# A change to a kernel

A Trainium2 kernel in raw Bass. Each change is traced through the code before it is run; then its result is given, and at the end why.

## The inputs

From the reference program:

~~~python
D_MODEL = 1024
BATCH = 1
SEQ = 512
DEPTH = 1
MEM_LEN = 256
POOL_WINDOWS = (2, 4, 8, 16)
POOL_GROUPS = 4
POOL_GROUP_DIM = D_MODEL // 8
POOL_DIM = POOL_GROUPS * POOL_GROUP_DIM
MLA_HEADS = 8
QK_NOPE_DIM = 128
QK_ROPE_DIM = 64
V_HEAD_DIM = 128
Q_LORA_RANK = 384
KV_LORA_RANK = 256
MLA_V_DIM = MLA_HEADS * V_HEAD_DIM
ROPE_THETA = 10000.0
Q_BLOCK = 128
XATTN_HEADS = 4
XATTN_HEAD_DIM = 128
XATTN_DIM = XATTN_HEADS * XATTN_HEAD_DIM
N_BRANCHES = 3
IN_SPLIT_SIZES = (POOL_DIM, Q_LORA_RANK, KV_LORA_RANK, QK_ROPE_DIM, XATTN_DIM, N_BRANCHES * D_MODEL)
D_IN = sum(IN_SPLIT_SIZES)
N_GROUPS = 4
EXPERTS_PER_GROUP = 8
N_EXPERTS = N_GROUPS * EXPERTS_PER_GROUP
TOP_K = 2
D_EXPERT = D_MODEL // 4
MOE_BLOCK = 128
RMS_EPS = 1e-6
NEG_INF = -1e30
DEPTH_2 = 2
HEAD_DIM = 64
A_Q_HEADS = 8
A_KV_HEADS = 2
WINDOW = 128
B_HEADS = 8
WIN_ROWS = 8
WIN_COLS = 16
QCOLS = 16
KCOLS = QCOLS + WIN_COLS
C_Q_HEADS = 8
C_KV_HEADS = 2
A_Q = A_Q_HEADS * HEAD_DIM
BRANCH_WIDTH = A_Q
def setup_inputs(seed=0):
    out = dict(first_inputs(seed))
    for name, value in second_inputs(seed + 1).items():
        if name != "x":
            out[name + "_2"] = value
    return out
def setup_inputs(seed=0):
    import zlib
    import numpy as np
    out = dict(_drawn_inputs(seed))
    spreads = {}
    factors = {'gate_b': 3.481,
     'q_norm_g': 3.494,
     'mem_norm_g': 3.924,
     'b_router_group': 5.914,
     'b_router_expert': 4.364,
     'ffn1_norm_2': 4.73,
     'mix_norm_2': 8.0,
     'sink_a_2': 8.0,
     'rpb_b_2': 6.037,
     'qnorm_c_2': 8.0,
     'knorm_c_2': 8.0,
     'ffn2_norm_2': 4.974,
     'final_norm_2': 2.728}
    for name, (base, spread) in spreads.items():
        noise = np.random.default_rng([zlib.crc32(name.encode()), seed]).standard_normal(out[name].shape)
        drawn = base * np.exp(spread * noise) if base else spread * noise
        out[name] = __import__('jax').numpy.asarray(drawn.astype(out[name].dtype))
    for name, factor in factors.items():
        out[name] = (out[name] * factor).astype(out[name].dtype)
    return out
~~~

## The kernel

This version passes the check below. Parts that the changes do not touch are left out, as marked.

~~~python
import math
from contextlib import ExitStack, contextmanager
import numpy as np
import concourse.bass as bass
from concourse import mybir
F32 = mybir.dt.float32
F32R = mybir.dt.float32r
I32 = mybir.dt.int32
ALU = mybir.AluOpType
ACT = mybir.ActivationFunctionType
AX = mybir.AxisListType
P = 128
D = 1024
DC = D // P
SEQ = 512
# ... lines 16 to 18 left out
HALF = L // 2
BANK = 512
# ... lines 21 to 24 left out
WIN_COLS = 16
PANEL = 8
N_FF = 2816 // P
QUAD = 4
GROUPS = (6, 8, 8)
GATE, UP, DOWN = "gate", "up", "down"
PLAN = []
# ... lines 32 to 35 left out
PAIRS = len(PLAN)
UNIT_PAIRS = N_FF // 2
CHAINED = 1
# ... lines 39 to 41 left out
    kind, g, _ = PLAN[number % PAIRS]
# ... lines 43 to 48 left out
def chunks_of(number):
    j = PLAN[number % PAIRS][2]
    return tuple(ORDER[2 * j:2 * j + 2]) if number // PAIRS == CHAINED else (2 * j, 2 * j + 1)
def in_tail(number):
    return number // PAIRS % 2 == 0 and PLAN[number % PAIRS][1] == len(GROUPS) - 1
EXPERTS = 32
N_GROUPS = 4
PER_GROUP = 8
LAYERS = 2
MLA_PAIRS = 4
BRANCH_CHUNKS = 4
# ... lines 60 to 64 left out
ACC_T, ACC_O = 2, 3
# ... lines 66 to 82 left out
G2 = {}
_at = 0
for _name, _n in (("mix", 8), ("ffn2", 8), ("next", 8), ("sink", 8), ("sink_meta", 2), ("qn", 1), ("kn", 1), ("qn_other", 1), ("kn_other", 1)):
    G2[_name] = _at
# ... lines 87 to 99 left out
    def next(self, name, k=1):
        self.n[name] = self.n.get(name, 0) + k
        return self.now(name)
# ... lines 103 to 112 left out
    def loop(self, eng, times, first=0, **per):
        per = {(("acc", int(k[3:])) if k.startswith("acc") else k): v for k, v in per.items()}
        assert per["panel"] % 2 == 0, "a loop's body takes panels from both slots alike"
        before = dict(self.n)
# ... lines 117 to 151 left out
class Step:
    def __init__(self, M, scores, lo, hi, turns, values, scale, mode="plain", table=None, head=None,
                 opens=False, closes=False, to=None, sink=None):
        self.M, self.scores, self.lo, self.hi, self.turns, self.values = M, scores, lo, hi, turns, values
        self.scale, self.mode, self.table, self.head = scale, mode, table, head
        self.opens, self.closes, self.to, self.sink = opens, closes, to, sink
class Product:
    def __init__(self, bank, opens, acts, low):
        self.bank, self.opens, self.acts, self.low = bank, opens, acts, low
EDGE, W_BANK, V_BANK, Q_BANK, EDGE_ODD = range(5)
PRODUCTS = [Product(EDGE, True, 1, ("pool", 1)), Product(V_BANK, True, 0, ("pool", 2)), Product(EDGE, False, 2, ("dve", 1)),
            Product(W_BANK, False, 5, ("pool", 3)), Product(EDGE, False, 3, ("dve", 2)), Product(Q_BANK, False, 6, ("dve", 3)),
            Product(EDGE, False, 4, ("pool", 4))]
A11, S1, S2, A12, S3, S4, A22 = range(7)
RAW = {A11: 0, A12: 2, A22: 3}
C11, C22, C12, C21 = range(4)
CORNER = {C11: (0, 0, W_BANK, A12), C22: (1, 1, V_BANK, S3), C12: (0, 1, Q_BANK, S4), C21: (1, 0, EDGE, A22)}
# ... lines 169 to 173 left out
        self.table, self.sink, self.opens, self.closes, self.to, self.late = table, sink, opens, closes, to, late
# ... lines 175 to 188 left out
def build(nc, mem, x, meta, positions, tables, g1, g2, tab, w8, wp, wexp, y, rows_in, rows_out):
# ... lines 190 to 194 left out
    with ctx:
# ... lines 196 to 203 left out
        fast_hi = sb("fast_hi", [P, QUAD, 7 * HALF], F32R)
# ... lines 205 to 208 left out
        fast_lo = sb("fast_lo", [P, QUAD, 7 * HALF], F32R)
# ... lines 210 to 259 left out
        p2 = sb("p2", [P, N_G2])
# ... lines 261 to 266 left out
        ps = ctx.enter_context(nc.psum_tensor("ps", [P, 2 * N_ACC, BANK], F32))
# ... lines 268 to 323 left out
        hid_ready = sem("hid_ready")
# ... lines 325 to 340 left out
        product_done = sem("product_done")
# ... lines 342 to 350 left out
        v_scaled = sem("v_scaled")
        b_ready = sem("b_ready")
        picked_used = sem("picked_used")
        v_ready = sem("v_ready")
# ... lines 355 to 396 left out
        def grouped_pairs(kind, meta=True):
# ... lines 398 to 400 left out
            for j in range(4):
                for i in range(4):
# ... lines 403 to 411 left out
                    pairs.append(Pair(
                        P, lambda h, j=j, i=i: qb[rows_of_head(h), j, META + P * i:META + P * (i + 1)],
                        keys, n + META, tiles,
                        lambda h, bank, i=i: ps[rows_of_head(h), bank, P * i:P * (i + 1)],
                        table=(lambda h, at=at, n=n: masks[:, at:at + n + META]) if windowed else None,
                        sink=(lambda h, j=j: 4 * h + j) if windowed else None, opens=i == 0, closes=i == 3, to=j,
                        late=j == 3, turns=turns))
            if not meta:
                return pairs
            last = 1 if windowed else 4
# ... lines 422 to 433 left out
        def blocked_pairs(meta=True):
            pairs = []
            for b in range(4):
                cols = slice(BLOCK_FROM[b], BLOCK_FROM[b] + KEY_COLS)
                table = lambda h, b=b: aux[:, h, TABLE_COLS * BLOCK_TYPE[b]:TABLE_COLS * (BLOCK_TYPE[b] + 1)]
                pairs.append(Pair(
# ... lines 440 to 442 left out
                    lambda h, bank, b=b: in_blocks(ps[rows_of_head(h), bank, :])[:, :, WIN_COLS * b:WIN_COLS * (b + 1)],
# ... lines 444 to 541 left out
        last_root = masks[:, 0:SEQ]
# ... lines 543 to 552 left out
        def opening(number):
# ... lines 554 to 561 left out
        def hi_at(p, i):
            w = P * deep_of(p)
            if i in (A11, S1, S2):
                return front_hi[:, BLOCK * i:BLOCK * i + w]
            return {A12: fourth_hi, S3: third_hi, S4: fifth_hi, A22: sixth_hi}[i][:, 0:w]
        def lo_at(p, i):
            w = P * deep_of(p)
            if i in (A11, S1, S2):
                return front_lo[:, BLOCK * i:BLOCK * i + w]
            return fourth_lo[:, 0:w] if i == A12 else back_lo[:, BLOCK * (i - S3):BLOCK * (i - S3) + w]
# ... lines 572 to 575 left out
        def v_halves(m, first=False):
            src = e_h_hi if first else flat(merged[:, 1:5, :])
            return src[:, 0:8 * m].rearrange("p (a c) -> p a c", c=m)
        def v_staged(m):
            return staged[:, 0:8 * m].rearrange("p (a c) -> p a c", c=m)
        VARIANTS = ((0, 2), (2, 2), (4, 3))
        def hidden(number, k, v, count, m, low):
            if k < 2:
                at = 7 * HALF * k + v * m
                return flat((h_lo if low else h_hi)[:, :, :])[:, at:at + count * m]
            if k == 3:
                tile = (tail_lo if low else tail_hi) if in_tail(number) else (k3_lo if low else k3_hi)
                return tile[:, v * m:(v + count) * m]
            if v < 2:
                return (k2_lo_a if low else k2_hi_a)[:, v * m:(v + count) * m]
            if v >= 4:
                return (k2_lo_c if low else k2_hi_c)[:, (v - 4) * m:(v - 4 + count) * m]
            at = 14 * HALF + (v - 2) * m
            return flat((h_lo if low else h_hi)[:, :, :])[:, at:at + count * m]
        fifth_product = s_all[:, 2 * L + BLOCK:2 * L + BLOCK + HALF]
        def bank_of(number, bank):
            return EDGE_ODD if bank == EDGE and number % 2 else bank
# ... lines 598 to 607 left out
        def _(pe):
# ... lines 609 to 623 left out
            def high_then_low(b, n, weights, acts, low):
                last = len(weights) - 1
# ... lines 626 to 629 left out
                pe.wait_ge(lo_done, low)
# ... lines 631 to 634 left out
            def product(b, n, weights, acts, ready=None):
                last = len(weights) - 1
# ... lines 637 to 723 left out
            def paired_attention(pairs, shape, begun=None):
# ... lines 725 to 753 left out
                def values(t):
# ... lines 755 to 764 left out
                    last = len(s.tiles) - 1
# ... lines 766 to 803 left out
            def merge(n, o_at, deep, written=None, at=0):
                chunks = 2 * BRANCH_CHUNKS if deep else BRANCH_CHUNKS
                acts = [pair(hid_hi, hid_lo, o_at + k, n, at) for k in range(chunks)]
# ... lines 807 to 1055 left out
            def unit_pair(number, n, first, behind):
                m = n // 2
                step = number // PAIRS
                kind, _, j = PLAN[number % PAIRS]
# ... lines 1060 to 1069 stand in the diff
                            pe.wait_ge(corner_taken, 4 * (number - 1))
                        if late:
                            pe.wait_ge(hid_ready, made)
                    if i == S1:
# ... lines 1074 to 1076 left out
                            pe.wait_ge(corner_taken, 4 * (number - 1) + C22 + 1)
                    if i == S2:
                        pe.wait_ge(w_begun, number + 1)
                    if i == S3:
# ... lines 1081 to 1117 stand in the diff
                    if step == 0:
                        pe.wait_ge(acc_free[2], T.now(("acc", 2)) + 1)
                    for bank, at, m in halves(n):
                        ins = pe.matmul(ps[:, Q_BANK + bank, 0:m], ones, merged[:, 0, at:at + m], start=True, stop=True)
                    ins.then_inc(norm_full, 1)
                for i in range(PAIRS):
                    unit_pair(PAIRS * step + i, n, i == 0, norm if i == 0 else None)
                T.turn = 3
# ... lines 1126 to 1196 left out
            pe.wait_ge(corner_taken, 4 * 4 * PAIRS)
            norm_sum(SEQ)
        @block.scalar
        def _(act):
            T = Tally()
            def split(m, count, width=PANEL):
                slot = m % 2
                act.wait_ge(raw_in[slot], 16 * count + 16)
# ... lines 1205 to 1444 left out
            def pair_high(number, i):
                if i == A11:
                    act.wait_ge(pair_in[number % 2], 16 * (1 + number % 2) * (number // 2 + 1))
                elif i not in RAW:
                    act.wait_ge({S1: s_one, S2: s_two if opening(number) else s_four, S3: s_three, S4: s_four}[i], number + 1)
                if number:
                    act.wait_ge(product_done, 7 * (number - 1) + i + 1)
                src = s_one_at(number) if i == S1 else pair_raw(number, RAW[i]) if i in RAW else s_bank(number, i)
                act.activation(hi_at(number, i), src, ACT.Copy).then_inc(pair_hi, 1)
            def edge_copied(number, m):
                act.wait_ge(product_done, 7 * number + A11 + 1)
                if number:
                    act.wait_ge(corner_taken, 4 * (number - 1) + C11 + 1)
                act.activation(ps[:, W_BANK, 0:m], ps[:, bank_of(number, EDGE), 0:m], ACT.Copy).then_inc(w_begun, 1)
            def fifth_copied(number, m):
                act.wait_ge(product_done, 7 * number + S1 + 1)
# ... lines 1461 to 1463 left out
            def first_copy(number):
# ... lines 1465 to 1467 left out
                act.activation(s_bank(number, S2), pair_raw(number, RAW[A11]), ACT.Copy).then_inc(first_copied, 1)
            def hidden_high(number, part, m):
                u, (v, count) = unit_pair_of(number), VARIANTS[part]
                if part == 0:
                    act.wait_ge(t_one, u + 1)
                    if in_tail(number):
                        act.wait_ge(product_done, 7 * (number + 1))
                else:
                    act.wait_ge(t_rest, 2 * u + part)
                act.activation(hidden(number, PLAN[number % PAIRS][2], v, count, m, False), flat(v_staged(m)[:, v + (v > 0):v + (v > 0) + count, :]),
                               ACT.Copy).then_inc(hid_hi_done, 1)
            def operand_high(k, m, v, at, count):
                act.wait_ge(v_ready, T.next("v"))
                first = at + (at > 0)
                act.activation(fast_hi[:, k, at * m:(at + count) * m], flat(v[:, first:first + count, :]), ACT.Copy).then_inc(v_hi, 1)
            def operand_highs(k, high, m, v):
                if high:
                    operand_high(k, m, v, 2, 2)
# ... lines 1486 to 1492 stand in the diff
                    act.wait_ge(b_ready, 3 * QUAD * step + 3 * k - 1 + high)
                x = X[:, c, L - n:L]
# ... lines 1495 to 1501 stand in the diff
                if d < DC - 2:
                    split(T.n["panel"] + 1, T.half("panel", 1))
                act.wait_ge(acc_free[b], count + 1)
                operand_chunk(step, d, gain, n, v_halves(n // 2))
            def mixer_chunk(d, gain, n):
                x = X[:, d, L - n:L]
                act.activation(hid_hi[:, d, 0:n], x, ACT.Copy, scale=gain[0][:, gain[1] + d:gain[1] + d + 1]).then_inc(x_hi, 1)
# ... lines 1509 to 1515 left out
            def ffn(step, n=L, chunk=None, load_layer=None):
                m = n // 2
                def chunks(number):
# ... lines 1519 to 1524 stand in the diff
                    before = PLAN[i - 1][0] if i else None
                    closes = g == len(GROUPS) - 1 and kind == DOWN
                    late = before == UP and kind == DOWN
                    if late:
# ... lines 1529 to 1532 left out
                    if first:
                        act.wait_ge(norm_full, step + 1)
                        src = ps[:, Q_BANK:Q_BANK + 2, 0:HALF] if n == L else ps[:, Q_BANK, 0:n]
                        act.activation(as_acc(inverse[:, 0:n], n), src, ACT.Sqrt, scale=1.0 / D).then_inc(root_ready, 1)
                        if load_layer is not None:
                            act.dma_start(p2[:, :], g2[load_layer, :, :]).then_inc(layer_in, 16)
                    if late:
# ... lines 1540 to 1545 stand in the diff
                        hidden_high(number - 1, 0, m)
                    fifth_copied(number, m)
                    if more:
                        pair_high(number + 1, A11)
                    if before == GATE:
                        corner(number - 1, C21, m)
                    if more:
# ... lines 1553 to 1563 stand in the diff
                        corner(number, C22, m)
                    if more:
                        pair_high(number + 1, S3)
                    if before == UP and not late:
                        hidden_high(number - 1, 2, m)
                    if more:
                        pair_high(number + 1, S4)
                    if kind == GATE:
                        corner(number, C12, m)
                    if closes and j == 2 and step % 2 == 0:
                        for one in range(2):
# ... lines 1575 to 1580 stand in the diff
            def mixer(layer, n, at):
                meta = n == L
                for kind in "abc":
                    if kind != "b":
                        table_at = COLUMNS["cos_" + kind][0]
                        act.dma_start(flat(cs[:, :, :]), tables[:, table_at:table_at + 2 * L]).then_inc(table_in, 16)
                    if kind == "b":
                        with T.loop(act, 2, **(PAIRED_LOOP if meta else CLOSING_LOOP)) as g:
                            for c in range(2):
                                for half in range(2):
                                    act.dma_start(aux[:, half, 0:3 * TABLE_COLS],
                                                  tab[bass.ds(layer * 8 + g * 4 + (2 * c + half), 1), :, :]
# ... lines 1593 to 1600 left out
                    else:
# ... lines 1602 to 1615 left out
                        def swap(c, b=None):
                            m, first = (n, at) if c else (L, 0)
                            src = t32[:, c % 3, first:L] if b is None else acc(b, m)
                            for to in range(4):
                                rows_to, rows_from = slice(32 * to, 32 * to + 32), slice(32 * (to ^ 1), 32 * (to ^ 1) + 32)
                                out = swapped_at[rows_to, c, first:L]
                                act.activation(out if b is None else as_acc(out, m), src[rows_from], ACT.Copy).then_inc(swapped, 1)
# ... lines 1623 to 1655 left out
            def first_operand(c):
                v, high = v_halves(HALF, c % 2 == 0), c // QUAD
                out = flat(v[:, 6:8, :] if high else v[:, 1:3, :])
                act.activation(out[:, 0:META], X[:, c, 0:META], ACT.Copy, scale=p1[:, G1["ffn1"] + c:G1["ffn1"] + c + 1])
                act.activation(out[:, META:L], X[:, c, META:L], ACT.Copy, scale=joint_gain[:, c:c + 1]).then_inc(v_scaled, 1)
            first_operand(0)
            first_operand(QUAD)
            for k in range(QUAD):
# ... lines 1664 to 1666 left out
                operand_highs(k, 0, HALF, v)
                if k == 0:
                    first_operand(QUAD + 1)
                operand_highs(k, 1, HALF, v)
                if k + 2 < QUAD:
                    act.wait_ge(b_ready, 3 * k + 3)
                    first_operand(k + 2)
                    first_operand(QUAD + k + 2)
                for i in {2: (A11, S1), 3: (S2, A12, S3, S4, A22)}.get(k, ()):
                    pair_high(0, i)
            T.acc(0)
            b, count = full(2)
            act.wait_ge(b_ready, 3 * QUAD)
            root(b, last_root, SEQ, D)
            T.next("raw", 2 * MEM_LOOP["raw"] + 1 + MLA_PAIRS * MLA_LOOP["raw"])
            for layer in range(LAYERS):
                closing = layer == LAYERS - 1
                n, at = (SEQ, META) if closing else (L, 0)
                def mixed(d):
                    act.wait_ge(layer_in, 16 * (layer + 1))
                    mixer_chunk(d, (p2, G2["mix"]), L)
                ffn(2 * layer, L, mixed, layer)
                if layer == 0:
                    act.dma_start(masks[:, :], tables[:, COLUMNS["band"][0]:COLUMNS["band"][0] + COLUMNS["band"][1]])\
                       .then_inc(table_in, 16)
                    act.dma_start(near, tables[0:64, COLUMNS["near"][0]:COLUMNS["near"][0] + COLUMNS["near"][1]])\
                       .then_inc(table_in, 16)
# ... lines 1694 to 1700 stand in the diff
            T = Tally()
            def full(b=None):
                b, k = T.acc(b)
# ... lines 1704 to 1707 left out
            def settle():
                ve.drain()
            def rows(ap, n):
                return as_acc(ap, n)
            def two_parts(hi, lo, value, signal):
                ve.tensor_scalar(hi, value, 1.0, None, ALU.mult)
                settle()
                ve.tensor_tensor(lo, value, hi.bitcast(F32), ALU.subtract).then_inc(signal, 1)
            def norm_tail(n, src, gain, chunks, write):
                b, k = skip()
                ve.wait_ge(acc_free[b], k + 1)
                ve.reciprocal(t32[:, 1, 0:n], t32[:, 1, 0:n])
                settle()
                for c in range(chunks):
                    write(c, src(c), p_of(gain, c), t32[:, 1, 0:n])
            def p_of(gain, c):
                tile, at = gain
                return tile[:, at + c:at + c + 1]
            def to_parts(hi, lo, n):
                def write(c, v, g, r):
# ... lines 1728 to 1730 left out
                    two_parts(hi(c), lo(c), y, h_ready)
# ... lines 1732 to 1738 left out
            def norm_of_summed(n, src, gain, write, layer=None):
                ve.drain().then_inc(sums_ready, 1)
                if layer is not None:
                    ve.wait_ge(layer_in, layer)
# ... lines 1743 to 1797 left out
            low, high = slice(0, 64), slice(64, 128)
# ... lines 1799 to 1845 left out
            def paired_attention(pairs, shape, where, begun=None, later=None):
# ... lines 1847 to 1868 left out
                def invert(t):
# ... lines 1870 to 1872 left out
                    ve.reciprocal(weigh[0:s.M, to:to + 2], weigh[0:s.M, at:at + 2]).then_inc(p_inverse, 1)
# ... lines 1874 to 1880 left out
                def weigh_out(t):
                    closed.append(t)
                    if pairs[t].to == "meta":
                        n, src, by = pairs[t].M, ps[:, 2 * ACC_T + 1, 2 * P:2 * P + pairs[t].M], meta_spread(pairs[t].M)
                        b, k = full(ACC_T)
                    else:
                        n, src, by = BANK, ps[:, 2 * ACC_O, :], spread
                        b, k = full(ACC_O)
                    ve.wait_ge(p_spread, kept + len(closed))
                    ve.tensor_tensor(weighted[:, 0, 0:n], src, by[:, 0:n], ALU.mult).then_inc(acc_free[b], 1)
# ... lines 1891 to 1918 left out
                last = len(pairs) - 1
# ... lines 1920 to 1928 left out
            def merge(n, deep, first, into, at=0, opens=False, between=()):
                by = at
                behind = list(between)
                def quarter(i):
# ... lines 1933 to 1940 left out
                    def up(d, g):
# ... lines 1942 to 1959 left out
                        if into:
                            settle()
                            hi, lo = (hid_hi, hid_lo) if first else (h_hi, h_lo)
# ... lines 1963 to 1995 left out
            def route():
# ... lines 1997 to 2085 left out
                count = ps[:, 2 * b, per * EXPERTS:(per + 1) * EXPERTS]
# ... lines 2087 to 2117 left out
                ve.tensor_tensor(at_column[:, :, :], in_steps(column_of, P), same_all(route_table("count"), P), ALU.is_equal)
# ... lines 2119 to 2160 left out
            def parts_of(n, src, gain, hi, lo, in_):
                def lo_part(c):
                    ve.wait_ge(normed_hi, uses[c])
                    ve.tensor_tensor(lo(c), t32[:, 2 * (c % 2), 0:n], hi(c).bitcast(F32), ALU.subtract).then_inc(h_ready, 1)
                uses = []
                for c in range(DC):
                    if c in in_:
                        ve.wait_ge(in_[c], 16)
                    ve.tensor_scalar(t32[:, 2 * (c % 2), 0:n], src(c), p_of(gain, c), None, ALU.mult).then_inc(normed_chunk, 1)
# ... lines 2170 to 2308 left out
                ve.tensor_scalar(t32[:, 2 * (d % 2), 0:SEQ], x_seq(d), p_of((p1, G1["ffn"]), d), None, ALU.mult)\
# ... lines 2310 to 2358 left out
            def pair_sum(number, i):
                if i == S3:
                    if opening(number):
                        ve.wait_ge(pair_in[number % 2], 16 * (1 + number % 2) * (number // 2 + 1))
                        first = pair_raw(number, 0)
                    else:
                        ve.wait_ge(first_copied, copies(number))
                        first = s_bank(number, S2)
                    ve.tensor_tensor(s_bank(number, S3), first, pair_raw(number, 1), ALU.subtract).then_inc(s_three, 1)
                elif i == S2 and not opening(number):
                    settle()
                    ve.tensor_tensor(s_bank(number, S2), pair_raw(number, RAW[A22]), s_bank(number, S3), ALU.subtract).then_inc(s_two, 1)
                elif i == S2:
                    ve.wait_ge(s_one, number + 1)
                    ve.tensor_tensor(s_bank(number, S2), s_one_at(number), pair_raw(number, 0), ALU.subtract).then_inc(s_two, 1)
                else:
                    settle()
                    ve.tensor_tensor(s_bank(number, S4), pair_raw(number, 2), s_bank(number, S2), ALU.subtract).then_inc(s_four, 1)
            def pair_low(number, i):
                ve.wait_ge(pair_hi, 7 * number + i + 1)
                ve.tensor_tensor(lo_at(number, i), s_bank(number, i), hi_at(number, i).bitcast(F32), ALU.subtract).then_inc(pair_lo_dve, 1)
            def hidden_low(number, part, m):
                (v, count), k = VARIANTS[part], PLAN[number % PAIRS][2]
                ve.wait_ge(hid_hi_done, 3 * unit_pair_of(number) + part + 1)
                ve.tensor_tensor(hidden(number, k, v, count, m, True), flat(v_staged(m)[:, v + (v > 0):v + (v > 0) + count, :]),
                                 hidden(number, k, v, count, m, False).bitcast(F32), ALU.subtract).then_inc(hid_ready, 1)
            def operand_low(k, m, v, at, count):
                ve.wait_ge(v_hi, T.next("v"))
# ... lines 2387 to 2393 stand in the diff
                    settle()
# ... lines 2395 to 2407 stand in the diff
                ve.tensor_tensor(merged[:, 0, 0:n], merged[:, 0, 0:n], chunk_squares(d, n), ALU.add)
                if d == DC - 1:
                    ve.drain().then_inc(sums_ready, 1)
            def operand_chunk(d, n, v):
                k, high = divmod(d, 2)
                ve.wait_ge(v_scaled, T.next("v_scaled"))
                operand_parts(k, high, n // 2, v, lambda: add_squares(d, n))
            def mixer_chunk(d, gain, n):
                ve.wait_ge(x_hi, T.next("x_hi"))
                ve.scalar_tensor_tensor(hid_lo[:, d, 0:n], X[:, d, L - n:L], p_of(gain, d), hid_hi[:, d, 0:n].bitcast(F32),
                                        ALU.mult, ALU.subtract).then_inc(h_ready, 1)
                add_squares(d, n)
            def corner_begun(number, one, m):
                row, half, _, behind = CORNER[one]
                kind = PLAN[number % PAIRS][0]
                ve.wait_ge(product_done, 7 * number + behind + 1)
# ... lines 2424 to 2428 left out
                else:
                    x = X[:, chunks_of(number)[row], L - 2 * m + half * m:L - 2 * m + (half + 1) * m]
# ... lines 2431 to 2436 left out
            def first_variant(m):
                v = v_staged(m)
                settle()
                ve.tensor_tensor(v[:, 0, :], v[:, 2, :], v[:, 1, :], ALU.subtract).then_inc(t_one, 1)
            def quarter_begun(number, m):
                ve.wait_ge(product_done, 7 * number + S2 + 1)
                ve.wait_ge(fifth_kept, number + 1)
                ve.tensor_tensor(ps[:, Q_BANK, 0:m], ps[:, bank_of(number, EDGE), 0:m], fifth_product[:, 0:m], ALU.add).then_inc(q_begun, 1)
# ... lines 2445 to 2463 stand in the diff
                        corner_kept(number - 1, C12, m)
                    if i:
                        corner_begun(number - 1, C21, m)
                    if late:
# ... lines 2468 to 2470 left out
                    if more:
                        pair_sum(number + 1, S3)
                    if late:
                        hidden_low(number - 1, 2, m)
                    if first:
                        ve.wait_ge(root_ready, step + 1)
                    quarter_begun(number, m)
                    if first:
                        ve.reciprocal(inverse[:, 0:m], inverse[:, 0:m])
                    if more:
                        pair_sum(number + 1, S2)
                        pair_sum(number + 1, S4)
                    if before == GATE:
                        corner_kept(number - 1, C21, m)
# ... lines 2485 to 2492 stand in the diff
                        corner_begun(number, C11, m)
                        ve.reciprocal(inverse[:, m:n], inverse[:, m:n])
                    else:
# ... lines 2496 to 2498 left out
                    corner_begun(number, C22, m)
                    if more:
                        pair_low(number + 1, S2)
# ... lines 2502 to 2508 stand in the diff
                        corner_kept(number, C22, m)
                    corner_begun(number, C12, m)
                    if kind == UP:
# ... lines 2512 to 2525 stand in the diff
                ve.tensor_scalar(sinks[:, 0:10], p2[:, G2["sink"]:G2["sink"] + 10], -1.0, None, ALU.mult)
                ve.tensor_scalar(sinks[:, 10:11], p2[:, G2["qn"]:G2["qn"] + 1], 64 ** -0.5, None, ALU.mult)
                ve.tensor_scalar(sinks[:, 11:12], p2[:, G2["qn_other"]:G2["qn_other"] + 1], 64 ** -0.5, None, ALU.mult)
# ... lines 2529 to 2531 left out
                for kind in "abc":
                    if kind == "b":
                        with T.loop(ve, 2, **(PAIRED_LOOP if meta else CLOSING_LOOP)) as g:
                            for c in range(2):
# ... lines 2536 to 2563 left out
                                def chunk(to, c=c, g=g):
                                    cols, count = (slice(0, META), META) if to == "meta" else (slice(META, L), BANK)
                                    return (slice(None), bass.ds(g * 2 + (O4 + c), 1), cols), weighted[:, :, 0:count]
# ... lines 2567 to 2648 left out
                    def chunks(to):
                        if to == "meta":
                            return ((slice(None), slice(O4, O4 + 4), slice(0, META)),
                                    weighted[:, 0, 0:4 * META].rearrange("p (a c) -> p a c", c=META))
                        return (slice(None), slice(O4 + to, O4 + to + 1), slice(META, L)), weighted[:, :, 0:BANK]
# ... lines 2654 to 2674 left out
                for d in range(DC):
# ... lines 2676 to 2683 left out
                    if d == 4:
                        pair_low(number, S3)
                        pair_low(number, S4)
# ... lines 2687 to 2697 left out
            for k in range(QUAD):
                for high in range(2):
                    ve.wait_ge(v_scaled, T.next("v_scaled"))
                    operand_parts(k, high, HALF, v_halves(HALF, k % 2 == 0))
                if k == 0:
                    b, count = full(0)
# ... lines 2704 to 2710 left out
                if k == 2:
                    pair_sum(0, S2)
                    pair_sum(0, S3)
            pair_low(0, S2)
            pair_sum(0, S4)
            pair_low(0, S3)
# ... lines 2717 to 2726 stand in the diff
            for layer in range(LAYERS):
                closing = layer == LAYERS - 1
                n, at = (SEQ, META) if closing else (L, 0)
                def mixed(d):
                    ve.wait_ge(layer_in, 16 * (layer + 1))
# ... lines 2732 to 2739 stand in the diff
        @block.gpsimd
        def _(pool):
            T = Tally()
# ... lines 2743 to 2754 left out
            def sum_one(number):
                pool.wait_ge(pair_in[number % 2], 16 * (1 + number % 2) * (number // 2 + 1))
                if number:
                    if opening(number - 1):
# ... lines 2759 to 2763 left out
            def pair_lows(number, which):
                for i in which:
                    pool.wait_ge(pair_hi, 7 * number + i + 1)
                    if i == S1:
                        pool.wait_ge(s_one, number + 1)
                    if i == A22:
# ... lines 2770 to 2772 left out
                    pool.tensor_tensor(lo_at(number, i), src, hi_at(number, i).bitcast(F32), ALU.subtract).then_inc(pair_lo_pool, 1)
# ... lines 2774 to 2868 left out
        def _(sp):
            T = Tally()
            for half in range(2):
                chunks = slice(DC // 2 * half, DC // 2 * (half + 1))
                sp.dma_start(X[:, chunks, META:L], x[:, chunks, :]).then_inc(x_in[half], 16)
# ... lines 2874 to 2934 left out
            for step in range(2 * LAYERS):
                number = PAIRS * step
                for i, (kind, g, j) in enumerate(PLAN):
# ... lines 2938 to 2940 left out
                    if step % 2 == 0 and kind == DOWN and g == len(GROUPS) - 1 and j == 1:
                        sp.wait_ge(hid_ready, 3 * UNIT_PAIRS * (step + 1))
                        load(PANEL)
                        load(PANEL)
                if step % 2 == 0:
                    several(MIX_PANELS - DC + 2)
                    sp.wait_ge(merged_ready, DC * (2 + step // 2))
# ... lines 2948 to 2991 left out
    put("count", np.tile(np.arange(P), (P, 1)))
# ... lines 2993 to 2997 left out
    after = np.where(p[None, :] <= p[:, None], 0, NEG)
    put("causal", np.concatenate([np.zeros((P, SEQ - P)), after], axis=1))
    before = np.where(p[None, :] >= p[:, None], 0, NEG)
# ... lines 3001 to 3017 left out
def weight_stream(a):
# ... lines 3019 to 3067 left out
    def ffn(w1, w2, order=range(DC)):
        for kind, g, j in PLAN:
            at, half = sum(GROUPS[:g]), GROUPS[g] // 2
            which = N_FF if kind == UP else 0
            def block(k, d, high):
                if kind != DOWN:
                    return block_of(w1, QUAD * high + k, P * (which + at + j + half * d))
                if k < half:
                    return block_of(w2, at + half * high + k, P * order[2 * j + d])
                return np.zeros((P, P), np.float32)
            fast.append(panels_of([block(k, d, high) for high in range(2) for d in range(2) for k in range(QUAD)], 4 * QUAD))
# ... lines 3079 to 3088 left out
        for n, kind in enumerate("abc"):
# ... lines 3090 to 3122 left out
    which = []
# ... lines 3124 to 3133 left out
        which.append(np.concatenate([at, last_row], axis=1))
    which = np.concatenate(which, axis=1)
# ... lines 3136 to 3170 left out
~~~

## The check

Each version is built for the chip and then run in the instruction-level simulator with its race detector on. The run must end, and the outputs must be finite and agree with the reference within bounds. A version can fail by a data race, a semaphore race, a deadlock, NaN or inf, wrong values, a read of memory that it has not written, or a refusal by the build. The simulator fills memory that was never written with NaN and refuses most reads of bytes that still belong to an earlier tile.

## Change 1, to the kernel above

~~~diff
--- before.py
+++ after.py
@@ -1060,10 +1060,13 @@
                 deep = deep_of(number)
                 late = kind == DOWN and j == 0
                 made = 3 * (units_ready(number) - 1)
-                for i, one in enumerate(PRODUCTS):
+                held = late or first
+                early = deep - 1 if held else deep
+                def begun(i):
                     if i == A11:
                         if first:
                             pe.wait_ge(acc_free[0], T.now(("acc", 0)) + 1)
+                            pe.wait_ge(b_ready, 3 * QUAD * step + 9)
                         if number == 0:
                             pe.matmul(ps[:, W_BANK, 0:m], ident, const[:, 0:m], start=True, stop=True)
                         if number > 1:
@@ -1081,37 +1084,50 @@
                         pe.wait_ge(q_begun, number + 1)
                     if i == A22:
                         pe.wait_ge(v_added, number + 1)
-                    if first and i in (A11, S2, A12):
-                        pe.wait_ge(b_ready, 3 * QUAD * step + {A11: 10, S2: 11, A12: 12}[i])
                     pe.wait_ge(pair_hi, 7 * number + i + 1)
-                    out = ps[:, bank_of(number, one.bank), 0:m]
-                    hi, lo = hi_at(number, i), lo_at(number, i)
-                    def part(k, weights, low, opening=False, last=False):
-                        if kind == DOWN:
-                            acts = hidden(number, k, one.acts, 1, m, low)
-                        else:
-                            acts = (fast_lo if low else fast_hi)[:, k, one.acts * m:(one.acts + 1) * m]
-                        return pe.matmul(out, weights[:, P * k:P * (k + 1)], acts, start=opening, stop=last,
-                                         skip_group_check=not one.opens)
-                    early = deep - 1 if late else deep
                     for k in range(early):
-                        part(k, hi, False, one.opens and k == 0)
-                        part(k, hi, True)
-                    by, count = one.low
+                        part(i, k, hi_at(number, i), False, PRODUCTS[i].opens and k == 0)
+                        part(i, k, hi_at(number, i), True)
+                    by, count = PRODUCTS[i].low
                     if by == "pool":
                         pe.wait_ge(pair_lo_pool, 4 * number + count)
                     else:
                         pe.wait_ge(pair_lo_dve, 3 * number + count)
                     for k in range(early):
-                        ins = part(k, lo, False, False, k == deep - 1)
+                        ins = part(i, k, lo_at(number, i), False, False, k == deep - 1)
+                    return ins
+                def ended(i):
+                    third = {A11: 1, S1: 1, S2: 2, A12: 3, S3: 2, S4: 3, A22: 3}[i]
                     if late:
-                        pe.wait_ge(hid_ready, made + {A11: 1, S1: 1, S2: 2, A12: 3, S3: 2, S4: 3, A22: 3}[i])
-                        part(early, hi, False)
-                        part(early, hi, True)
-                        ins = part(early, lo, False, False, True)
+                        pe.wait_ge(hid_ready, made + third)
+                    else:
+                        pe.wait_ge(b_ready, 3 * QUAD * step + 9 + third)
+                    part(i, early, hi_at(number, i), False)
+                    part(i, early, hi_at(number, i), True)
+                    return part(i, early, lo_at(number, i), False, False, True)
+                def part(i, k, weights, low, opening=False, last=False):
+                    one = PRODUCTS[i]
+                    if kind == DOWN:
+                        acts = hidden(number, k, one.acts, 1, m, low)
+                    else:
+                        acts = (fast_lo if low else fast_hi)[:, k, one.acts * m:(one.acts + 1) * m]
+                    return pe.matmul(ps[:, bank_of(number, one.bank), 0:m], weights[:, P * k:P * (k + 1)], acts, start=opening,
+                                     stop=last, skip_group_check=held or not one.opens)
+                if held:
+                    begun(A11)
+                    begun(S1)
+                    ended(A11).then_inc(product_done, 1)
+                    ended(S1).then_inc(product_done, 1)
+                else:
+                    begun(A11).then_inc(product_done, 1)
+                    begun(S1).then_inc(product_done, 1)
+                if behind is not None:
+                    behind()
+                for i in (S2, A12, S3, S4, A22):
+                    ins = begun(i)
+                    if held:
+                        ins = ended(i)
                     ins.then_inc(product_done, 1)
-                    if i == S1 and behind is not None:
-                        behind()
             def ffn(step, n=L):
                 def norm():
                     pe.wait_ge(sums_ready, T.next("sums"))
@@ -1486,7 +1502,7 @@
                     operand_high(k, m, v, 4, 3)
                 else:
                     operand_high(k, m, v, 0, 2)
-            def operand_chunk(step, d, gain, n, v):
+            def operand_begun(step, d, gain, n, v):
                 k, high = divmod(d, 2)
                 c = ORDER[d]
                 if k:
@@ -1495,7 +1511,9 @@
                 act.activation(flat(v[:, 6:8, :] if high else v[:, 1:3, :]), x, ACT.Copy,
                                scale=gain[0][:, gain[1] + c:gain[1] + c + 1]).then_inc(v_scaled, 1)
                 act.activation(chunk_squares(d, n), x, ACT.Square).then_inc(x_squared, 1)
-                operand_highs(k, high, n // 2, v)
+            def operand_chunk(step, d, gain, n, v):
+                operand_begun(step, d, gain, n, v)
+                operand_highs(d // 2, d % 2, n // 2, v)
             def projected_chunk(step, d, gain, n):
                 b, count = full(d % 2)
                 T.next("panel")
@@ -1519,6 +1537,9 @@
                     for one, d in ((C12, 0), (C21, 1)):
                         act.wait_ge(corner_taken, 4 * number + one + 1)
                         chunk(2 * PLAN[number % PAIRS][2] + d)
+                def highs(number, high):
+                    if step == CHAINED:
+                        operand_highs(PLAN[number % PAIRS][2], high, m, v_staged(m))
                 for i, (kind, g, j) in enumerate(PLAN):
                     number = PAIRS * step + i
                     first, more = i == 0, chained(number)
@@ -1540,6 +1561,8 @@
                         hidden_high(number - 1, 2, m)
                     elif more:
                         first_copy(number + 1)
+                    if closes and j:
+                        chunks(number - 1)
                     if i:
                         pair_high(number, A22)
                     if before == UP and not late:
@@ -1553,11 +1576,13 @@
                         pair_high(number + 1, S1)
                         pair_high(number + 1, S2)
                     if closes and j:
-                        chunks(number - 1)
+                        highs(number - 1, 0)
                     if kind == GATE:
                         corner(number, C11, m)
                     if more:
                         pair_high(number + 1, A12)
+                    if closes and j:
+                        highs(number - 1, 1)
                     if before == UP and not late:
                         hidden_high(number - 1, 1, m)
                     if kind == GATE:
@@ -1575,6 +1600,8 @@
                             split(T.n["panel"] + one, (T.n["panel"] + one) // 2)
                     if i == PAIRS - 1:
                         chunks(number)
+                        highs(number, 0)
+                        highs(number, 1)
                         if more:
                             pair_high(number + 1, A22)
                 T.turn = 3
@@ -1694,7 +1721,7 @@
                 mixer(layer, n, at)
                 ffn(2 * layer + 1, n,
                     (lambda d: last_chunk(d, n)) if closing else
-                    (lambda d: operand_chunk(2 * layer + 2, d, (p2, G2["next"]), n, v_staged(n // 2))))
+                    (lambda d: operand_begun(2 * layer + 2, d, (p2, G2["next"]), n, v_staged(n // 2))))
             sum_root(SEQ)
         @block.vector
         def _(ve):
@@ -2387,7 +2414,7 @@
                 cols, first = slice(at * m, (at + count) * m), at + (at > 0)
                 ve.tensor_tensor(fast_lo[:, k, cols], flat(v[:, first:first + count, :]), fast_hi[:, k, cols].bitcast(F32),
                                  ALU.subtract).then_inc(b_ready, 1)
-            def operand_parts(k, high, m, v, between=None):
+            def operand_variants(high, m, v):
                 if high:
                     ve.tensor_tensor(v[:, 3:5, :], v[:, 7:8, :].to_broadcast([P, 2, m]), v[:, 0:3:2, :],
                                      ALU.subtract).then_inc(v_ready, 1)
@@ -2395,13 +2422,17 @@
                     ve.tensor_tensor(v[:, 5, :], v[:, 6, :], v[:, 3, :], ALU.subtract).then_inc(v_ready, 1)
                 else:
                     ve.tensor_tensor(v[:, 0, :], v[:, 2, :], v[:, 1, :], ALU.subtract).then_inc(v_ready, 1)
-                if between is not None:
-                    between()
+            def operand_lows(k, high, m, v):
                 if high:
                     operand_low(k, m, v, 2, 2)
                     operand_low(k, m, v, 4, 3)
                 else:
                     operand_low(k, m, v, 0, 2)
+            def operand_parts(k, high, m, v, between=None):
+                operand_variants(high, m, v)
+                if between is not None:
+                    between()
+                operand_lows(k, high, m, v)
             def add_squares(d, n):
                 ve.wait_ge(x_squared, T.next("x_squared"))
                 settle()
@@ -2445,19 +2476,26 @@
             def fifth_added(number, m):
                 ve.wait_ge(product_done, 7 * number + S3 + 1)
                 ve.tensor_tensor(ps[:, V_BANK, 0:m], ps[:, bank_of(number, EDGE), 0:m], fifth_product[:, 0:m], ALU.add).then_inc(v_added, 1)
-            def ffn(step, n, chunk):
+            def ffn(step, n, ended):
                 m = n // 2
+                def chunk_begun(d):
+                    if step == CHAINED:
+                        ve.wait_ge(v_scaled, T.next("v_scaled"))
+                        settle()
+                        operand_variants(d % 2, m, v_staged(m))
+                def chunk_ended(d):
+                    if step == CHAINED:
+                        add_squares(d, n)
+                        operand_lows(d // 2, d % 2, m, v_staged(m))
+                    else:
+                        settle()
+                        ended(d)
                 for i, (kind, g, j) in enumerate(PLAN):
                     number = PAIRS * step + i
                     first, more = i == 0, chained(number)
                     before = PLAN[i - 1][0] if i else None
                     late = before == UP and kind == DOWN
                     closes = g == len(GROUPS) - 1 and kind == DOWN
-                    if kind == DOWN and step == 0 and g == 0:
-                        if j == 0:
-                            invert_final()
-                        for d in chunks_of(number):
-                            scale_final(d)
                     if closes and j == 0:
                         ve.memset(merged[:, 0, :], EPS * D / P)
                     if before == GATE:
@@ -2485,8 +2523,8 @@
                     if before == UP and not late:
                         hidden_low(number - 1, 0, m)
                     if closes and j:
-                        settle()
-                        chunk(2 * (j - 1))
+                        chunk_begun(2 * (j - 1))
+                        chunk_begun(2 * (j - 1) + 1)
                     settle()
                     if first:
                         fifth_added(number, m)
@@ -2502,7 +2540,7 @@
                     if kind == GATE:
                         corner_kept(number, C11, m)
                     if closes and j:
-                        chunk(2 * (j - 1) + 1)
+                        chunk_ended(2 * (j - 1))
                     if before == UP and not late:
                         hidden_low(number - 1, 1, m)
                     if kind == GATE:
@@ -2512,14 +2550,24 @@
                         first_variant(m)
                     if more:
                         pair_low(number + 1, S3)
+                    if closes and j:
+                        chunk_ended(2 * (j - 1) + 1)
+                    if more:
                         pair_low(number + 1, S4)
                     if before == UP and not late:
                         hidden_low(number - 1, 2, m)
+                    if step == 0 and i in (1, 3):
+                        invert_final(i // 2)
+                    if step == 0 and g < 2 and more and PLAN[i + 1][:2] == (DOWN, 0):
+                        settle()
+                        for d in chunks_of(number + 1):
+                            scale_final(d)
                     if i == PAIRS - 1:
                         corner_begun(number, C21, m)
                         settle()
                         for d in range(2):
-                            chunk(2 * j + d)
+                            chunk_begun(2 * j + d)
+                            chunk_ended(2 * j + d)
                 T.turn = 3
             def mixer(n, at, number):
                 meta = n == L
@@ -2717,10 +2765,10 @@
             pair_low(0, S4)
             final_root = skip(2)
             ve.memset(vb_flat[:, P * META_TILE:P * (META_TILE + 1)], 0.0)
-            def invert_final():
+            def invert_final(half):
                 ve.wait_ge(acc_free[final_root[0]], final_root[1] + 1)
-                ve.reciprocal(last_root, last_root)
-                settle()
+                part = last_root[:, SEQ // 2 * half:SEQ // 2 * (half + 1)]
+                ve.reciprocal(part, part)
             def scale_final(c):
                 x_c = x_seq(c)
                 ve.scalar_tensor_tensor(x_c, x_c, p_of((p1, G1["final"]), c), last_root, ALU.mult, ALU.mult)
@@ -2732,8 +2780,7 @@
                     mixer_chunk(d, (p2, G2["mix"]), L)
                 ffn(2 * layer, L, mixed)
                 mixer(n, at, PAIRS * (2 * layer + 1))
-                ffn(2 * layer + 1, n,
-                    (lambda d: add_squares(d, n)) if closing else (lambda d: operand_chunk(d, n, v_staged(n // 2))))
+                ffn(2 * layer + 1, n, (lambda d: add_squares(d, n)) if closing else None)
             def write_y(c, v, g, r):
                 ve.scalar_tensor_tensor(merged[:, c, 0:SEQ], v, g, r, ALU.mult, ALU.mult).then_inc(y_ready, 1)
             norm_tail(SEQ, x_seq, (p1, G1["final2"]), DC, write_y)
~~~

### Trace

1. Diff, hunk by hunk.
 - PE `unit_pair`: the product loop becomes `begun`, `ended`, `part`. `held = late or first`. A first pair waits on `b_ready` at +9, then per product at +10..+12. Held pairs run A11 and S1 interleaved in EDGE and V_BANK.
 - ACT `operand_chunk`: split into `operand_begun` (scale, square) and `operand_highs`.
 - ACT `ffn`: `chunks(number - 1)` moves before `pair_high(number, A22)`. `highs` go after S2 and after A12, and at the last pair.
 - ACT call: the chained lambda becomes `operand_begun`.
 - DVE: `operand_parts` split into `operand_variants` and `operand_lows`; `chunk_begun` and `chunk_ended` are placed in `ffn`.
 - DVE: `invert_final` works by halves at i = 1, 3. `scale_final` runs at the end of the iteration before each (DOWN, 0, j).
 - DVE call: the chained lambda becomes None.

2. Do the `b_ready` counts match the operands? `operand_lows` increments once for high 0 (variants 0-1) and twice for high 1 (variants 2-3, then 4-6), so 3 per k and 12 per step. +9 means k = 0..2 are finished, which is exactly what `for k in range(early)` reads with deep 4 and early 3. For k = 3 the acts are A11→1 (+10), S1→0 (+10), S2→2 (+11), A12→5 (+12), S3→3 (+11), S4→6 (+12), A22→4 (+12). The table `third` gives 1,1,2,3,2,3,3. Every read is behind its own increment.

3. Are the accumulation flags still right? Held: `start` comes at k == 0 of A11 (EDGE) and S1 (V_BANK), and `stop` only in `ended`. In `begun`, `k == deep - 1` never holds when early is deep-1. Not held: early is deep and stop is set at the last k. Interleaving opens two groups, but in two banks; the Trainium skill's PSUM page says `first_mm` clears only its own 2 KiB bank, so S1's start cannot erase A11's partial sum. `skip_group_check=held or ...` covers the two open groups. `part` is defined after `begun` but before any call.

4. Can `begun(S1)` before `ended(A11)` block? Its printed waits are `corner_taken` to C22 of number-1, `pair_hi`, and `pair_lo_pool` count 2. Where `chained(number - 1)`, ACT issues `pair_high(number, S1)` in iteration number-1, waiting on `product_done` 7*(number-1)+2, a previous product; for the other first pairs it is issued before the `ffn` loop. C22 of number-1 is taken in DVE iteration number-1. None of these needs A11 of this pair. `edge_copied` waits for A11's increment, and S2 waits on `w_begun` later on PE. `product_done` rises A11 then S1, in PE order. No cycle.

5. Does the weaker first wait (+9 instead of +10) expose a bank? At the chained step, +9 comes before DVE's C21 of number-1. With GROUPS (6, 8, 8) the pair count appears to be 34, so a first number is even and writes EDGE, while number-1 has EDGE_ODD. EDGE itself is kept by `corner_taken, 4 * (number - 1)`, and V_BANK by `4 * (number - 1) + C22 + 1`. After a mixer the projection chunks lie in accumulators 0 and 1. Bank 0 is kept by `acc_free[0]`; for bank 2 the lines 1074 to 1076, just under `if i == S1`, are left out. The printed lines show no fault there, and +10 came from d = 6, which alone does not name the release of d = 7 either.

6. Does `norm` still come safely? `behind()` runs after both held ends and before S2, as before. It needs `sums_ready`, which DVE gives, in steps 1 to 3, in `add_squares(7)`; PE's preceding `b_ready` waits need only d = 6 lows (+10). On DVE d = 6 precedes d = 7, so no cycle through these waits. Bank 4, the second half of the norm, was read by C21 of number-1 before `sums_ready` on the same queue.

7. ACT/DVE order in the chained closing pairs, j = 1 (k = 0). DVE takes C21(number-1); ACT passes `chunks`, writing v[6:8] and v[1:3] and both squares. ACT then does A22, fifth copy, A11, S1, S2. DVE does `quarter_begun` (needs fifth copy), sums S2/S4, `chunk_begun(0)`, `chunk_begun(1)` giving `v_ready` 1, 2, 3. ACT `highs(…, 0)` needs the first; A12; `highs(…, 1)` the others. DVE `chunk_ended(0)` needs the first `v_hi`, and `chunk_ended(1)` comes after `pair_low` S3, whose high ACT issues after `highs(…, 1)`. Each wait points backwards: no deadlock.

8. Are variants read before written? v0 is written in `chunk_begun(2j)`; `chunk_begun(2j+1)` has `settle()` before reading v0 and v2; line 2394 settles before v5 = v6 - v3. The Vector page warns that a same-engine read after write needs more than the pipeline drain. The explicit `ve.drain()` inside `settle` stands here.

9. Staging reuse, middle trip j = 2 (k = 1). `operand_begun(2)` waits 3*1-1 = 2: lows of variants 0-1 and 2-3 finished, so v1 and v2 are free (v2's last reader is the variants instruction, earlier). `operand_begun(3)` waits 3: v6 and v7 free. v0 and v3..v5 are rewritten by DVE after its own lows, each of which waited for ACT's read through `v_hi`. Last pair: k = 3 waits 8 and 9, met in that iteration's `chunk_ended(5)`; then `highs` follow both begins, and DVE `chunk_ended(6)` waits for the first of them, `chunk_ended(7)` for the second. Closed by `wait_ge(b_ready, 3 * QUAD * step + 3 * k - 1 + high)`.

10. Squares: ACT now writes d = 2j and 2j+1 together. In the old code the second square was not held by `add_squares(2j)` either: its ACT highs needed only `v_ready`, issued before `between()`. So the buffers must already differ by d. Reuse by d+2 is held: `add_squares(2j+1)` precedes the lows that raise `b_ready`. In steps 0, 2 and 3, `chunks` waits before the even chunk for C12, which DVE takes after the even `chunk_ended`, and before the odd chunk for C21, which it takes after both. The layout of `chunk_squares` is left out.

11. Counts: `T.next("v_scaled")` is taken once per d only at step 1, where ACT's `operand_begun` increments once. ended=None is never called, since layer 0's second `ffn` is step 1 == CHAINED. Step 3 calls `add_squares`, and steps 0 and 2 call `mixed`, each preceded by a settle.

12. `invert_final`: i = 1 gives half 0, i = 3 gives half 1, columns 0:256 and 256:512. The first DOWN of group 0 follows four GATE and three UP pairs, so both halves precede the scaling; a `settle()` stands before the scale. Each (DOWN, 0, j) has one predecessor pair with g at most 1 if groups run in order, so each row is scaled once, through `chunks_of(number + 1)`. PLAN's construction is left out. The add into those X rows begins in the next iteration, after further settles. The removed settle after the reciprocal is thus replaced. X's startup readers were finished before `v_scaled`, hence before the +12 that DVE itself passed.

13. Weighing. No printed line gives a fault. The riskiest new access is S1's opening into V_BANK before the last operand chunk is ready; the printed closing line is the `corner_taken … C22 + 1` wait, with the after-mixer case resting on lines left out. Next is the doubled `operand_begun`, closed by its `b_ready` wait. The forecast is a pass; if it fails, a data race on bank 2 or on the squares is the likeliest.

Verdict before the run: it passes the check (chance of passing: 77 in 100).

### Result

The version passed the check.

## Why change 1 passed

A near version failed with a data race:

~~~text
RaceCondition: Single-core race (core 0)
READ(staged_60) without proper synchronization with prior op WRITE(staged_60) which is DVE instruction #2476, but this READ is only synchronized with DVE instructions through #2474.
Prior Instruction I-36318 : DVE TensorTensor wait:S[v_scaled]>=17 out=[dt.float32@staged_60_set:[[2112, 128], [1, 264]]] in=[dt.float32@staged_60_set+528:[[2112, 128], [1, 264]], dt.float32@staged_60_set+264:[[2112, 128], [1, 264]]] op=AluOpType.subtract  update:S[v_ready]++1
[cut]
~~~

From that version to this one:

~~~diff
--- before.py
+++ after.py
@@ -2482,4 +2482,5 @@
                     if step == CHAINED:
                         ve.wait_ge(v_scaled, T.next("v_scaled"))
+                        settle()
                         operand_variants(d % 2, m, v_staged(m))
                 def chunk_ended(d):
~~~

In `chunk_begun`, v0 is written for an even d by `v[:, 2, :] - v[:, 1, :]`. The next call, for odd d, reads v0 in `v[:, 7:8, :].to_broadcast([P, 2, m]) - v[:, 0:3:2, :]`. The change puts these two DVE calls back to back: formerly the lows of the even chunk and its squares stood between them. The new `settle()`, that is `ve.drain()`, ahead of `operand_variants` now orders them.

The near version differs only by that `settle()`. Its message names the writer: a subtract into `staged_60_set` at offset 0 from offsets 528 and 264, each 264 long, so v0 = v2 - v1 with m = 264, waiting on `v_scaled` >= 17. Steps that consume 8 each fit this: the 17th is d = 0 of the chained chunks. The reader's instruction is cut from the message. ACT's read of v0 waits on `v_ready`, which this writer raises, and DVE's lows wait on `v_hi` behind that read. A drain on DVE ahead of `operand_variants` was the only line added, so the reader is the odd chunk's subtract on DVE. The waits on `v_scaled` prove ACT's writes, not DVE's own write of v0, for which ACT had not yet waited. The Trainium skill's VectorE page states the rule: the pipeline flush does not make a same-engine read after write safe. The message shows the checker applying it.

On a chip. No chip run of this version is shown, and a pass in the simulator leaves that open.

The trace in hindsight. The forecast was right. Step 8 decided it: it quoted `settle()` between the v0 write and the odd chunk's read, the line the near version lacks. Step 11 is false in "taken once per d only at step 1": the startup loop also executes `ve.wait_ge(v_scaled, T.next("v_scaled"))`, 8 times, and `operand_chunk` takes it too; the message's first chained wait is 17. Its conclusion, one take per increment, stands.

The pass settles, for the simulator, the doubts of steps 5, 10 and 12, which rested on left-out lines: the bank 2 waits after a mixer, the layout of `chunk_squares`, and PLAN's order. Step 13 ranked bank 2 and the squares as likeliest to race; the near run shows the staged variants to be the tight place.

To carry over. When a change moves work out from between two Vector instructions where the second reads what the first wrote, check that an explicit drain or a semaphore wait that covers the first still stands between them; a wait on another engine's semaphore covers it only if that engine was itself ordered behind the completion of the first, directly or through other waits, before it signalled.
